# A change to a kernel

A Trainium2 kernel in raw Bass. Each change is traced through the code before it is run; then its result is given, and at the end why.

## The inputs

From the reference program:

~~~python
D_MODEL = 1024
BATCH = 1
SEQ = 256
DEPTH = 2
RMS_EPS = 1e-6
ROPE_THETA = 10000.0
ATTN_Q_BLOCK = 128
MLA_HEADS = 4
MLA_NOPE_DIM = 128
MLA_ROPE_DIM = 64
MLA_V_DIM = 128
MLA_QK_DIM = MLA_NOPE_DIM + MLA_ROPE_DIM
MLA_Q_RANK = 384
MLA_KV_RANK = 256
MLA_WIDTH = MLA_HEADS * MLA_V_DIM
DN_HEADS = 4
DN_HEAD_DIM = 128
DN_WIDTH = DN_HEADS * DN_HEAD_DIM
DN_CONV = 4
DN_CHUNK = 64
DIL_WINDOWS = (128, 512, 2048)
DIL_DILATIONS = (1, 4, 16)
DIL_GROUPS = 3
DIL_HEADS_PER_GROUP = 4
DIL_HEAD_DIM = 128
DIL_QKV_WIDTH = DIL_GROUPS * DIL_HEADS_PER_GROUP * DIL_HEAD_DIM
DIL_WIDTH = DIL_HEADS_PER_GROUP * DIL_HEAD_DIM
DIL_BLOCK = 128
N_BRANCHES = 3
BRANCH_WIDTH = 512
IN_SPLITS = (MLA_Q_RANK, MLA_KV_RANK + MLA_ROPE_DIM, MLA_WIDTH,
             3 * DN_WIDTH, DN_HEADS, DN_HEADS, DN_WIDTH,
             3 * DIL_QKV_WIDTH, DIL_WIDTH,
             N_BRANCHES * D_MODEL)
kernel_name = "hybrid_mla_gdn_dilated_gated_merge"
_drawn_inputs = setup_inputs
def setup_inputs(seed: int = 0) -> dict:
    key = jax.random.key(seed)
    ks = jax.random.split(key, 24)
    f32 = jnp.float32
    def normal(k, shape, fan_in):
        return jax.random.normal(k, shape, f32) * (fan_in ** -0.5)
    def gain(k, shape):
        return 1.0 + 0.02 * jax.random.normal(k, shape, f32)
    x = jax.random.normal(ks[0], (BATCH, SEQ, D_MODEL), f32)
    offsets = jax.random.randint(ks[1], (BATCH, 1), 0, 1024, dtype=jnp.int32)
    positions = jnp.arange(SEQ, dtype=jnp.int32)[None, :] + offsets
    dt = jnp.exp(jax.random.uniform(ks[14], (DEPTH, DN_HEADS), f32, math.log(1e-3), math.log(1e-1)))
    return {
        "x": x,
        "positions": positions,
        "norm_g": gain(ks[2], (DEPTH, D_MODEL)),
        "w_in": normal(ks[3], (DEPTH, D_MODEL, IN_WIDTH), D_MODEL),
        "mla_q_a_norm_g": gain(ks[4], (DEPTH, MLA_Q_RANK)),
        "mla_w_q_b": normal(ks[5], (DEPTH, MLA_Q_RANK, MLA_HEADS * MLA_QK_DIM), MLA_Q_RANK),
        "mla_kv_a_norm_g": gain(ks[6], (DEPTH, MLA_KV_RANK)),
        "mla_w_kv_b": normal(ks[7], (DEPTH, MLA_KV_RANK, MLA_HEADS * (MLA_NOPE_DIM + MLA_V_DIM)), MLA_KV_RANK),
        "mla_q_norm_g": gain(ks[8], (DEPTH, MLA_QK_DIM)),
        "mla_k_norm_g": gain(ks[9], (DEPTH, MLA_QK_DIM)),
        "dn_conv_w": normal(ks[10], (DEPTH, DN_CONV, 3 * DN_WIDTH), DN_CONV),
        "dn_a_log": jnp.log(jax.random.uniform(ks[11], (DEPTH, DN_HEADS), f32, 1.0, 16.0)),
        "dn_dt_bias": dt + jnp.log(-jnp.expm1(-dt)),
        "dn_out_norm_g": gain(ks[12], (DEPTH, DN_HEAD_DIM)),
        "dil_q_norm_g": gain(ks[13], (DEPTH, DIL_HEAD_DIM)),
        "dil_k_norm_g": gain(ks[15], (DEPTH, DIL_HEAD_DIM)),
        "w_branch": normal(ks[16], (DEPTH, N_BRANCHES, BRANCH_WIDTH, D_MODEL), BRANCH_WIDTH),
        "w_out": normal(ks[17], (DEPTH, D_MODEL, D_MODEL), D_MODEL),
    }
def setup_inputs(seed=0):
    import zlib
    import numpy as np
    out = dict(_drawn_inputs(seed))
    spreads = {}
    factors = {'norm_g': 3.564,
     'mla_q_a_norm_g': 8.0,
     'mla_kv_a_norm_g': 8.0,
     'mla_q_norm_g': 8.0,
     'mla_k_norm_g': 8.0,
     'dn_out_norm_g': 6.846,
     'dil_q_norm_g': 8.0,
     'dil_k_norm_g': 8.0}
    for name, (base, spread) in spreads.items():
        noise = np.random.default_rng([zlib.crc32(name.encode()), seed]).standard_normal(out[name].shape)
        drawn = base * np.exp(spread * noise) if base else spread * noise
        out[name] = __import__('jax').numpy.asarray(drawn.astype(out[name].dtype))
    for name, factor in factors.items():
        out[name] = (out[name] * factor).astype(out[name].dtype)
    return out
~~~

## The kernel

This version passes the check below. Parts that the changes do not touch are left out, as marked.

~~~python
from contextlib import ExitStack
import numpy as np
import concourse.bass as bass
from concourse import mybir
ALU = mybir.AluOpType
ACT = mybir.ActivationFunctionType
AX = mybir.AxisListType
F32 = mybir.dt.float32
F32R = mybir.dt.float32r
I32 = mybir.dt.int32
P = 128
NT = 2
# ... lines 13 to 16 left out
HD = 128
W = H * HD
# ... lines 19 to 22 left out
Q_RANK, KV_RANK, ROPE = 384, 256, 64
# ... lines 24 to 28 left out
SUB = 32
GROUPS_OF = 4
EACH = SUB // GROUPS_OF
SOLVE_FIRST, SOLVE_UNITS = 26, 8
# ... lines 33 to 39 left out
for _name, _n in (("q_lat", Q_RANK), ("kv_lat", KV_RANK + ROPE), ("z0", W), ("dn", 3 * W), ("ab", 2 * H),
                  ("z1", W), ("dil", 3 * GROUPS * W), ("z2", W), ("gate", BRANCHES * D)):
# ... lines 42 to 51 left out
def unit_list():
    def halves(what, i, n):
        return [(what, i, hf, KC // 2, n) for hf in range(2)]
    def merged(n, c):
        return (halves("z", n, W) if c == 0 else []) + halves("gate", 2 * n + c, 512) + [("branch", 2 * n + c, 0, W // P, 512)]
    us = halves("latkv", 0, KV_RANK + ROPE) + halves("latq", 0, Q_RANK + 2 * H) + halves("dn", 0, W)
    us += [("qb", j, 0, Q_RANK // P, 2 * QK) for j in range(2)] + halves("dn", 1, W)
    us += [("kvb", j, 0, KV_RANK // P, 4 * HD) for j in range(2)] + halves("dn", 2, W)
    dil = [halves("dil", i, W) for i in range(3 * GROUPS)]
# ... lines 61 to 77 left out
def solve_parts():
    rows = list(range(0, SUB - 1, 2))
    cuts = [round(len(rows) * n / SOLVE_UNITS) for n in range(SOLVE_UNITS + 1)]
    return [rows[a:b] for a, b in zip(cuts, cuts[1:])]
def step_table():
# ... lines 83 to 96 left out
    put(14, ("tr", "mkn", 0), ("tr", "mkn", 1), ("dn_cv", 1, 1), ("dn_bT", 0, 0), ("dn_bT", 0, 1), ("dn_ss", 0))
# ... lines 98 to 100 left out
    put(18, ("pv", "m", 1, 1), ("dn_bT", 1, 0), ("dn_bT", 1, 1), ("dn_ss", 1), ("m_out",), ("d_tables",))
    put(19, ("dn_bE", 1, 0))
    put(20, ("dn_bE", 1, 1))
    put(21, ("dn_cv", 2, 1))
    put(22, ("dn_th", 2), ("dn_silu", 2))
    put(23, ("dn_decay",), ("dn_bT", 2, 0), ("dn_bT", 2, 1))
    put(24, ("ahead",), ("dn_kkE",), ("dn_Uc",), ("dn_qkE",))
    put(25, ("dn_G",))
    for n, pairs in enumerate(solve_parts()):
        put(SOLVE_FIRST + n, ("dn_S", n))
    put(SOLVE_FIRST + SOLVE_UNITS, ("dn_T",), ("dn_wide",))
    put(36, ("dn_X",))
    put(37, ("dn_kd",), ("dn_TX",))
    put(38, ("dn_u", 0), ("dn_u", 1), ("dn_w",))
    put(40, ("dn_ds", 0))
    put(41, ("dn_ws", 1), ("dn_dec", 1))
    put(42, ("dn_ds", 1))
    put(43, ("dn_ws", 2), ("dn_dec", 2))
    put(44, ("dn_ds", 2))
    put(45, ("dn_ws", 3))
    put(46, ("dn_oc", 0), ("dn_oc", 1), ("dn_o", 0), ("dn_o", 1))
    put(47, ("dn_oss", 0), ("dn_oss", 1), ("dn_on",))
    for g in range(GROUPS):
        b = 20 + 6 * g
        put(b, ("d_rs", g, 0), ("d_rope", g, 0), *([("d_scale", g, 0)] if g in APART else []))
        put(b + 2, ("tr", "dq", 2 * g), ("tr", "dq", 2 * g + 1), ("d_rs", g, 1), ("d_rope", g, 1),
            ("d_scale", g, 1), *([("dn_row",), ("dn_kk",), ("dn_qk",)] if g == 0 else []))
# ... lines 128 to 164 left out
    for layer in range(DEPTH):
# ... lines 166 to 182 left out
def unit_bank(u, t):
    return t + {("latq", 0): 2, ("qb", 0): 2, ("dn", 1): 2, ("kvb", 1): 4, ("dn", 2): 2}.get(UNITS[u][:2], 0)
def banks(step):
# ... lines 186 to 202 left out
    if k == "dn_bT" and a[0] == 2:
        return [7 - a[1]]
    if k == "dn_bT":
# ... lines 206 to 208 left out
    if k in ("dn_u", "dn_oc"):
        return [2 + a[0]]
    if k == "dn_o":
        return [5 + a[0]]
    if k in ("dn_row", "dn_X"):
        return [2]
    if k == "dn_kk":
        return [3]
    if k == "dn_qk":
# ... lines 218 to 220 left out
    if k == "dn_TX":
        return [3]
    if k == "dn_ws":
        return [2]
    if k == "dn_ds":
# ... lines 226 to 245 left out
for _name, _n in (("ident", P), ("inv", ROPE // 2 + HD // 2),
                  ("inv_n", GROUPS), ("inv_d", 1), ("inv_hd", 1), ("inv_rope", 1), ("eps", 1), ("eps_hd", 1), ("half", 1), ("q_scale", 1),
                  ("qk_scale", 1), ("power", 1), ("chunk", 2), ("one", 1), ("tri", P), ("same", P), ("not_tri", CH), ("first", SUB * EACH), ("mask_m", 2 * P), ("mask_0", 2 * P), *[(f"mask_{a}", P) for a in APART]):
# ... lines 249 to 261 left out
def shape_tables():
# ... lines 263 to 273 left out
    row, column = np.divmod(np.arange(SUB * EACH)[None, :], EACH)
    put("first", row == column * GROUPS_OF + i % SUB // EACH)
# ... lines 276 to 288 left out
def hybrid_trunk(nc, x, positions, norm_g, w_in, mla_q_a_norm_g, mla_w_q_b, mla_kv_a_norm_g, mla_w_kv_b,
                 mla_q_norm_g, mla_k_norm_g, dn_conv_w, dn_a_log, dn_dt_bias, dn_out_norm_g,
                 dil_q_norm_g, dil_k_norm_g, w_branch, w_out, tables, out):
    with ExitStack() as ctx:
# ... lines 293 to 309 left out
        z = v3(sb("z", NT * W)[:, :], NT)
        dn = sb("dn", 10 * NT * W)
# ... lines 312 to 314 left out
        def dnbuf(i):
            return v3(dn[:, i * NT * W:(i + 1) * NT * W], NT)
        def heads(ap):
            return ap.rearrange("p (h d) -> p h d", h=H)
        def chunked(i, j):
            a = i * NT * W + j * NT * H * CH
            return dn[:, a:a + NT * H * CH].rearrange("p (t h c) -> p t h c", t=NT, h=H)
# ... lines 322 to 324 left out
        th = dnbuf(2)
        kbg = dnbuf(7)
        kdec = dnbuf(8)
        vb = dnbuf(9)
        def compact(i, j, k, n=1):
            a = i * NT * W + j * NT * H * CH + k * NT * H * SUB
            return dn[:, a:a + n * NT * H * SUB].rearrange("p (b c) -> p b c", c=SUB)
        d_Dt, X = chunked(0, 0), compact(0, 1, 0)
# ... lines 333 to 341 stand in the diff
        U_n, TT_n = (v.rearrange("p t h c -> p (t h) c") for v in (d_U, d_TT))
        wT, vnew = dnbuf(1), dnbuf(5)
        wT_c = wT.rearrange("p t (h c i) -> p (t h) c i", h=H, c=2)
        def half_rows(c, i):
            return slice(c * CH + i * SUB, c * CH + (i + 1) * SUB)
        def columns(i, j):
            return dn[:, i * NT * W + j * W:i * NT * W + (j + 1) * W]
        kd = [columns(0, 0), columns(2, 0), kdec[:, 1, :]]
# ... lines 350 to 378 left out
        m_o = [mq.rearrange("p t n -> p (t n)")[:, t * W:(t + 1) * W] for t in range(NT)]
# ... lines 380 to 413 left out
        def const(name):
            a, n = TAB[name]
            return tab[:, a:a + n]
# ... lines 417 to 421 left out
        ident = const("ident")
# ... lines 423 to 426 left out
        def over_heads(ap):
            return ap.unsqueeze(1).broadcast_to([P, H, ap.shape[-1]])
        def per_head(ap, n=HD, h=H):
            return ap.unsqueeze(2).broadcast_to([P, h, n])
# ... lines 431 to 443 left out
        def full(step, layer, i=0):
            b = banks(step)[i]
            return bank_full[b], OPEN + TURN[(layer, step, b)] + 1
        def free(step, layer, i=0):
            b = banks(step)[i]
            return bank_free[b], OPEN + TURN[(layer, step, b)]
        def taken(step, layer, i=0):
            b = banks(step)[i]
            return bank_free[b], OPEN + TURN[(layer, step, b)] + 1
        def part(engine, step):
            key = f"{engine}_{step[0]}"
            if key not in part_done:
                part_done[key] = sem(key)
            return part_done[key]
        def after(engine, step, layer):
            return part(engine, step), PLACE[(layer, step)] + 1
# ... lines 460 to 470 left out
        def block_taken(u, layer, t=1):
# ... lines 472 to 487 left out
        def sources(u, p, layer):
# ... lines 489 to 502 left out
            c = {"latkv": lambda: COL["kv_lat"], "dn": lambda: COL["dn"] + i * W, "z": lambda: COL[f"z{i}"],
                 "gate": lambda: COL["gate"] + i * 512,
                 "dil": lambda: COL["dil"] + (i % 3) * GROUPS * W + (i // 3) * W}[what]()
# ... lines 506 to 508 left out
        def _(sp):
            def to_parity(pairs, done):
                for dst, src in pairs:
# ... lines 512 to 517 left out
            for layer in range(DEPTH):
                for u in range(NU):
                    what, i, hf, nk, n = UNITS[u]
                    for p in range(PIECES):
# ... lines 522 to 526 left out
                        for c, src in sources(u, p, layer):
                            sp.dma_start(dst[:, :, c:c + src.shape[-1]], src).then_inc(raw_loaded[q % RAW], 16)
# ... lines 529 to 534 left out
                    if u == ROOTS_BEHIND:
                        sp.wait_ge(*after("gpsimd", ("norm",), layer))
                        to_parity([(roots_par.unsqueeze(3), roots.unsqueeze(3))], roots_moved)
                    if u == SUMS_BEHIND:
                        sp.wait_ge(*taken(("pv", 0, 1, 0), layer))
                        to_parity([(og[0].unsqueeze(1), og[2].unsqueeze(1)), (nmx[:, 1].unsqueeze(1), nmx[:, 0].unsqueeze(1)),
                                   (den[:, 1].unsqueeze(1), den[:, 0].unsqueeze(1))], sums_moved)
                    if u == 1:
                        if layer > 0:
                            sp.wait_ge(*after("gpsimd", ("d_tables",), layer - 1))
                        for name, src in (("a_log", dn_a_log), ("dt", dn_dt_bias), ("mk", mla_k_norm_g), ("mq", mla_q_norm_g),
                                          ("dq", dil_q_norm_g), ("dk", dil_k_norm_g), (f"dn{layer}", dn_out_norm_g)):
                            v = src[layer]
                            sp.dma_start(gains(name), v.unsqueeze(0).broadcast_to([P, v.shape[0]])).then_inc(gains_loaded, 16)
# ... lines 549 to 555 left out
        def _(pe):
            mm, tr = nc.tensor.matmul, nc.tensor.transpose
            def unit(step, layer):
# ... lines 559 to 573 left out
                def by_feature(hi, lo, a, k, first, last):
                    for f in range(2):
                        o = ps[b][:, f * S:(f + 1) * S]
                        c = slice((2 * t + f) * P, (2 * t + f + 1) * P)
                        mm(o, hi[:, k, c], src[0][:, a, :], start=first and f == 0, stop=False, skip_group_check=True)
# ... lines 579 to 581 left out
                for p in range(PIECES):
# ... lines 583 to 589 left out
                    for k in range(k1 - k0):
                        a = at_k + k0 + k
                        if what == "dn":
                            last = by_feature(hi, lo, a, k, starts and p == k == 0, ends(u, p) and k == k1 - k0 - 1)
                            continue
# ... lines 595 to 666 left out
            def sc(step, layer):
# ... lines 668 to 674 left out
                for n, h in enumerate(range(H) if t == 0 or a in APART else (2 * j, 2 * j + 1)):
                    if a in APART:
                        last = mm(ps[b][:, n * P:(n + 1) * P], dqT[:, h, tok], dkT[:, h, tok], start=True, stop=True)
                        continue
# ... lines 679 to 711 left out
            def dn_gc(step, layer):
# ... lines 713 to 716 left out
                for i, w in enumerate((const("tri"), const("same"), const("chunk")[:, 0:1].broadcast_to([P, P]),
                                       const("chunk")[:, 1:2].broadcast_to([P, P]))):
# ... lines 719 to 729 left out
            def dn_row(step, layer):
                blocks(step, layer, 0, lambda o, t, h, c, r: mm(o, g_[r, t, h:h + 1].broadcast_to([CH, CH]), const("tri")[r, r], start=True, stop=True))
            def rstd_row(step, layer):
# ... lines 733 to 735 left out
                for t in range(NT):
                    last = mm(ps[b][:, t * P:(t + 1) * P], rstd[:, t:t + 1].broadcast_to([P, P]), ident, start=True, stop=True)
                last.then_inc(bank_full[b], 1)
            def dn_bT(step, layer):
# ... lines 740 to 745 left out
            def dn_kk(step, layer):
                pe.wait_ge(*after("vector", ("dn_silu", 1), layer))
                blocks(step, layer, 0, lambda o, t, h, c, r: mm(o, chunk_of(kT, t, h, c), chunk_of(kT, t, h, c), start=True, stop=True))
            def dn_qk(step, layer):
                pe.wait_ge(*after("vector", ("dn_silu", 1), layer))
                blocks(step, layer, 0, lambda o, t, h, c, r: mm(o, chunk_of(kT, t, h, c), chunk_of(qT, t, h, c), start=True, stop=True))
            def across(b, product):
                for n in range(NT * H):
                    for c in range(2):
                        lo, hi = half_rows(c, 0), half_rows(c, 1)
                        last = product(ps[b][:, n * SUB:(n + 1) * SUB], n, lo, hi)
                return last
            def dn_X(step, layer):
                b = banks(step)[0]
                pe.wait_ge(*after("vector", ("dn_T",), layer))
                pe.wait_ge(*free(step, layer))
                across(b, lambda o, n, lo, hi: mm(o[hi, :], U_n[lo, n, SUB:CH], d_T[lo, n, :], start=True, stop=True)).then_inc(bank_full[b], 1)
            def dn_TX(step, layer):
                b = banks(step)[0]
                pe.wait_ge(*taken(("dn_X",), layer))
                pe.wait_ge(*free(step, layer))
                across(b, lambda o, n, lo, hi: mm(o[lo, :], X[hi, n, :], d_Tt[hi, n, :], start=True, stop=True)).then_inc(bank_full[b], 1)
            def dn_u(step, layer):
                t = step[1]
                wait_taken(step, layer, ("dn_bT", 2, t))
                pe.wait_ge(*taken(("dn_TX",), layer))
                pe.wait_ge(*after("scalar", ("dn_wide",), layer))
                pe.wait_ge(*after("vector", ("dn_wide",), layer))
# ... lines 774 to 791 left out
            def dn_ds(step, layer):
# ... lines 793 to 797 left out
                else:
                    wait_taken(step, layer, ("dn_ws", c))
                four(step, layer, lambda o, h: mm(o, kd[c][:, h * P:(h + 1) * P], hd(vnew, t, h), start=True, stop=True))
            def dn_ws(step, layer):
# ... lines 802 to 807 left out
                wait_taken(step, layer, ("dn_ds", c - 1))
                four(step, layer, lambda o, h: mm(o, hd(wT, t, h), states[c][:, h * P:(h + 1) * P], start=True, stop=True))
            def dn_oc(step, layer):
                t = step[1]
                wait_taken(step, layer, ("dn_qk",))
                pe.wait_ge(*taken(("dn_ws", 2 * t + 1), layer))
# ... lines 814 to 820 left out
            def dn_o(step, layer):
                t = step[1]
                wait_taken(step, layer, ("dn_ds", 2 * t))
# ... lines 824 to 855 left out
        def _(act):
            av = nc.scalar.activation
            def own_next(ins, layer):
                seen["scalar"] += 1
                ins.then_inc(own["scalar"], 1)
                act.wait_ge(own["scalar"], seen["scalar"])
# ... lines 862 to 960 left out
            def split_hi(step, layer, k0, dst, scale, n=2):
                act.wait_ge(*full(step, layer))
                for j in range(n):
                    to = dst[0][:, k0 + j]
                    src = ps[banks(step)[0]][:, j * S:(j + 1) * S]
                    last = av(to, src if len(to.shape) == 2 else v3(src, NT), ACT.Copy, scale=scale(k0 + j))
# ... lines 967 to 1008 left out
            def dn_decay(step, layer):
                act.wait_ge(*after("vector", ("dn_row",), layer))
                av(d_Dt, d_Dt, ACT.Exp).then_inc(part("scalar", step), 1)
            def dn_Uc(step, layer):
                act.wait_ge(*taken(("dn_kk",), layer))
                for c in range(2):
                    for i in range(2):
                        r = half_rows(c, i)
                        last = act.copy(d_Uc[r], U_n[r, :, i * SUB:(i + 1) * SUB])
                last.then_inc(part("scalar", step), 1)
            def dn_wide(step, layer):
                act.wait_ge(*after("vector", ("dn_T",), layer))
                for c in range(2):
                    for i in range(2):
                        r = half_rows(c, i)
                        last = act.copy(TT_n[r, :, i * SUB:(i + 1) * SUB], d_Tt[r])
                last.then_inc(part("scalar", step), 1)
            def dn_kd(step, layer):
                act.wait_ge(*full(("dn_X",), layer))
                act.wait_ge(*taken(("dn_qk",), layer))
                for c, src in enumerate((kdec[:, 0, :], kdec[:, 0, :], kdec[:, 1, :])):
                    last = av(kd[c], src, ACT.Copy, scale=const("chunk")[:, c % 2:c % 2 + 1])
# ... lines 1031 to 1036 left out
            def dn_th(step, layer):
                if step[1] > 0:
                    act.wait_ge(*after("scalar", ("dn_ss", step[1] - 1), layer))
                act.wait_ge(*after("vector", ("dn_cv", step[1], 1), layer))
                av(th, conv[step[1]], ACT.Tanh).then_inc(part("scalar", step), 1)
            def dn_ss(step, layer):
                i = step[1]
                for t in range(NT):
                    act.wait_ge(*full(("dn_bT", i, t), layer))
                    b = banks(("dn_bT", i, t))[0]
# ... lines 1047 to 1050 left out
            def copies(step, layer):
# ... lines 1052 to 1057 left out
                if k == "tr":
                    what = a[0]
                    if what == "mkp":
                        for e in range(2):
                            last = av(mkpT[:, e, :], src[:, 0:S], ACT.Copy, scale=const("chunk")[:, e:e + 1])
# ... lines 1063 to 1110 left out
            parts = {"prep": prep, "d_first": d_first, "evict": evict, "evict_z": evict, "norm": norm, "q_sq": q_sq, "k_sq": k_sq, "xT": xT, "mT": mT, "latT": latT, "yT": yT_step, "lat_norm": lat_norm,
                     "dn_ea": dn_ea, "rstd_row": rstd_row_copy, "dn_g0": dn_g0, "dn_gc": dn_gc, "dn_decay": dn_decay, "dn_kd": dn_kd, "dn_Uc": dn_Uc, "dn_wide": dn_wide, "dn_w": dn_w, "dn_th": dn_th, "dn_ss": dn_ss, "pv": pv, "soft": soft, "d_c0": d_c0,
# ... lines 1113 to 1115 left out
            for r0, src in ((PRM_CONV, dn_conv_w.rearrange("l j (f p) -> (j f) l p", p=P)), (PRM_LAT, mla_q_a_norm_g.rearrange("l (c p) -> c l p", p=P)),
                            (PRM_LAT + Q_RANK // P, mla_kv_a_norm_g.rearrange("l (c p) -> c l p", p=P))):
                act.dma_start(v3(prm_rows[r0:r0 + src.shape[0], :], DEPTH), src).then_inc(start["rows_loaded"], 16)
            act.wait_ge(start["tab_first"], 16)
            av(ea[:, 0:1], const("half"), ACT.Sin)
# ... lines 1121 to 1137 left out
        def _(dve):
            tt, ts, stt = nc.vector.tensor_tensor, nc.vector.tensor_scalar, nc.vector.scalar_tensor_tensor
            def own_next(ins, layer):
                seen["vector"] += 1
                ins.then_inc(own["vector"], 1)
                dve.wait_ge(own["vector"], seen["vector"])
# ... lines 1144 to 1154 left out
            def evict(step, layer):
                u = step[1]
                what, i, hf, nk, n = UNITS[u]
                if what == "z":
                    for t in range(NT):
                        dve.wait_ge(z_tanh[t], layer * BRANCHES + (A, C, B).index(i) + 1)
                        stt(z[:, t, :], z[:, t, :], 1.0, ps[t][:, 0:n], ALU.add, ALU.mult).then_inc(bank_free[t], 1)
                elif what == "branch":
# ... lines 1163 to 1165 left out
                    for t in range(NT):
                        dve.wait_ge(*full(bank_unit(u, t), layer))
                        dst = mixed[:, t, (i % 2) * n:(i % 2 + 1) * n] if i // 2 == A else gate[:, t, :]
                        ins = stt(dst, gate[:, t, :], 1.0, ps[t][:, 0:n], ALU.add, ALU.mult)
                        ins.then_inc(bank_free[t], 1)
                        if step[0] == "evict_last":
# ... lines 1172 to 1174 left out
                            ins = tt(m, m, gate[:, t, :], ALU.add)
                    if step[0] == "evict_last":
                        ins.then_inc(part("vector", step), 1)
                elif what == "dn":
                    if i == 0:
                        dve.wait_ge(*taken(("rstd_row",), layer))
                    for j in range(2):
                        b = unit_bank(u, j)
                        dve.wait_ge(*full(bank_unit(u, j), layer))
                        tt(mix[i][:, 2 * j:2 * j + 2, :], v3(ps[b][:, :], 2), row_of_roots.unsqueeze(1).broadcast_to([P, 2, S]), ALU.mult)\
                            .then_inc(bank_free[b], 1)
                elif what == "out":
                    for t in range(NT):
                        dve.wait_ge(*full(bank_unit(u, t), layer))
                        c = slice(i * n, (i + 1) * n)
                        tt(xs[:, t, c], xs[:, t, c], ps[t][:, 0:n], ALU.add).then_inc(bank_free[t], 1)
            def split_lo(step, layer, k0, dst, scale, n=2):
                b = banks(step)[0]
                dve.wait_ge(*after("scalar", step, layer))
                for j in range(n):
                    to, src = dst[1][:, k0 + j], ps[b][:, j * S:(j + 1) * S]
                    last = stt(to, src if len(to.shape) == 2 else v3(src, NT), scale(k0 + j), dst[0][:, k0 + j].bitcast(F32),
# ... lines 1197 to 1207 left out
            def dn_g0(step, layer):
                dve.wait_ge(gains_loaded, (layer + 1) * (7 * 16))
                dve.wait_ge(*block_taken(unit_of("latq", 0), layer))
                own_next(tt(a1, ab[:, :, 0:H], gains("dt").unsqueeze(1).broadcast_to([P, NT, H]), ALU.add), layer)
                stt(na, a1, -1.0, a1, ALU.mult, ALU.min).then_inc(part("vector", step), 1)
            def dn_g1(step, layer):
                dve.wait_ge(*after("scalar", ("dn_g0",), layer))
                own_next(stt(rl, a1, 0.0, lnp, ALU.max, ALU.add), layer)
                ts(beta, bt, 0.5, 0.5, ALU.mult, ALU.add)
                stt(g_, rl, -1.0, ea.unsqueeze(1).broadcast_to([P, NT, H]), ALU.mult, ALU.mult).then_inc(part("vector", step), 1)
# ... lines 1218 to 1226 left out
            def per_chunk(ap):
                return ap.unsqueeze(3).broadcast_to([P, NT, H, CH])
            def flat_heads(ap):
                return ap.rearrange("p t h c -> p (t h) c")
            def over_blocks(ap):
                return ap.unsqueeze(1).broadcast_to([P, NT * H, CH])
            def dn_row(step, layer):
# ... lines 1234 to 1237 left out
                stt(flat_heads(d_Dt), flat_heads(d_Dt), 0.0, over_blocks(const("not_tri")), ALU.min, ALU.add).then_inc(part("vector", step), 1)
            def dn_cv(step, layer):
# ... lines 1240 to 1242 left out
                dve.wait_ge(*block_taken(unit_of("dn", i), layer, j))
# ... lines 1244 to 1249 left out
                for k in range(1, CONV):
                    for n in range(2):
                        y = feat[i][:, 2 * j + n, k:S]
                        ins = stt(y, mix[i][:, 2 * j + n, 0:S - k], tap(k, n), y, ALU.mult, ALU.add)
# ... lines 1254 to 1256 left out
            def dn_silu(step, layer):
                i = step[1]
                dve.wait_ge(*after("scalar", ("dn_th", i), layer))
                stt(conv[i], th, 1.0, conv[i], ALU.add, ALU.mult).then_inc(part("vector", step), 1)
            def dn_bT(step, layer):
# ... lines 1262 to 1266 left out
            def dn_bE(step, layer):
                _, i, t = step
                b = banks(("dn_bT", i, t))[0]
                if t == 0:
                    dve.wait_ge(*after("gpsimd", ("dn_ss", 1), layer))
                dve.wait_ge(*full(("dn_bT", i, t), layer))
# ... lines 1273 to 1276 left out
            def dn_decay(step, layer):
                dve.wait_ge(*after("gpsimd", ("dn_ss", 1), layer))
                dve.wait_ge(*after("scalar", step, layer))
                tt(d_Dt, d_Dt, per_chunk(rk), ALU.mult).then_inc(part("vector", step), 1)
            def dn_kk(step, layer):
                b = banks(("dn_kk",))[0]
                dve.wait_ge(*after("vector", ("dn_decay",), layer))
                dve.wait_ge(*full(("dn_kk",), layer))
                tt(d_U, chunk_bank(b), d_Dt, ALU.mult).then_inc(bank_free[b], 1)
            def dn_qk(step, layer):
                b = banks(("dn_qk",))[0]
                dve.wait_ge(*full(("dn_qk",), layer))
                tt(Aqk, chunk_bank(b), d_Dt, ALU.mult).then_inc(bank_free[b], 1)
            def dn_G(step, layer):
                dve.wait_ge(*after("scalar", ("dn_Uc",), layer))
                if layer == 0:
                    dve.wait_ge(start["tab_loaded"], 16)
                blocks_of = d_Uc.rearrange("p n i -> p i n").unsqueeze(2).broadcast_to([P, SUB, GROUPS_OF, NT * H])
# ... lines 1295 to 1317 stand in the diff
                dve.wait_ge(*full(step, layer))
                factor = per_head(brk.rearrange("p t h -> p (t h)"), SUB, NT * H)
                for c in range(2):
                    r = half_rows(c, 1)
                    last = tt(X[r], small_bank(b)[r], factor[r], ALU.mult)
                last.then_inc(bank_free[b], 1)
            def small_bank(b):
                return ps[b][:, 0:NT * H * SUB].rearrange("p (b c) -> p b c", c=SUB)
            def dn_TX(step, layer):
                b = banks(step)[0]
                dve.wait_ge(*full(step, layer))
                for c in range(2):
                    r = half_rows(c, 0)
                    last = ts(TT_n[r, :, SUB:CH], small_bank(b)[r], -1.0, None, ALU.mult)
                last.then_inc(bank_free[b], 1)
            def dn_wide(step, layer):
                for c in range(2):
                    last = nc.vector.memset(TT_n[half_rows(c, 1), :, 0:SUB], 0.0)
                last.then_inc(part("vector", step), 1)
            def dn_ws(step, layer):
# ... lines 1338 to 1342 left out
            def dn_ds(step, layer):
# ... lines 1344 to 1348 left out
                else:
                    dve.wait_ge(*after("gpsimd", ("dn_dec", c), layer))
                    tt(states[c + 1], states[c + 1], ps[b][:, :], ALU.add).then_inc(bank_free[b], 1)
            def dn_oc(step, layer):
# ... lines 1353 to 1356 left out
            def dn_o(step, layer):
                t = step[1]
                b = banks(step)[0]
                dve.wait_ge(*taken(("dn_oc", t), layer))
                dve.wait_ge(*full(step, layer))
                r = slice(CH if t == 0 else 0, P)
                for h in range(H):
                    o = o_sb[r, t, h * P:(h + 1) * P]
                    last = stt(o, ps[b][r, h * P:(h + 1) * P], rqg[r, t, h:h + 1], o, ALU.mult, ALU.add)
                last.then_inc(bank_free[b], 1)
            def dn_oss(step, layer):
                t = step[1]
                dve.wait_ge(*after("gpsimd", ("dn_o", t), layer))
                nc.vector.tensor_reduce(oss[:, t, :], heads(o_sq[:, t, :]), AX.X, ALU.add).then_inc(part("vector", step), 1)
# ... lines 1371 to 1377 left out
            def k_norm(step, layer):
                dve.wait_ge(*after("gpsimd", ("k_rs",), layer))
                dve.wait_ge(*after("gpsimd", ("m_tables",), layer))
                for t in range(NT):
                    for h in range(H):
                        k = kv[:, t, h * 2 * HD:h * 2 * HD + HD]
                        last = stt(k, k, hrs[:, t, 2 * H + h:2 * H + h + 1], gains("mk")[:, 0:HD], ALU.mult, ALU.mult)
                last.then_inc(part("vector", step), 1)
            def sc(step, layer):
# ... lines 1387 to 1389 left out
                m = const(f"mask_{a}") if a in APART else const(f"mask_{a}")[:, (1 - t) * P:2 * P]
# ... lines 1391 to 1395 left out
                tt(Sc[t][:, hs, 0:nk], ps[b][:, :].rearrange("p (h k) -> p h k", k=nk), m.unsqueeze(1).broadcast_to([P, n, nk]), ALU.add)\
                    .then_inc(bank_free[b], 1)
            def soft(step, layer):
# ... lines 1399 to 1401 left out
                if a in APART:
                    own_next(nc.vector.tensor_reduce(mx[:, n, t, :], Sc[t][:, :, 0:P], AX.X, ALU.max), layer)
                    ts(nmx[:, n, t, :], mx[:, n, t, :], -1.0, None, ALU.mult).then_inc(part("vector", step), 1)
                    return
                own_next(nc.vector.tensor_reduce(mx[:, n, t, :], Sc[t], AX.X, ALU.max), layer)
                dve.wait_ge(*after("gpsimd", ("q_rs",) if a == "m" else ("d_rs", a, 0), layer))
                root = hrs[:, t, 0:H] if a == "m" else d_root[d_slot(3 * a)][:, t, :]
                stt(nmx[:, n, t, :], mx[:, n, t, :], -1.0, root, ALU.mult, ALU.mult).then_inc(part("vector", step), 1)
# ... lines 1410 to 1424 left out
            def d_rope(step, layer):
# ... lines 1426 to 1434 left out
                tt(g4, s4, rg[name][0].unsqueeze(2).broadcast_to([P, NT, H, HD]), ALU.mult)
                own_next(tt(s4, s4, rg[name][1].unsqueeze(2).broadcast_to([P, NT, H, HD]), ALU.mult), layer)
                n = HD // 2
                x, v = (b.rearrange("p t (h d) -> p (t h) d", h=H) for b in (gate, stg))
                tt(x[:, :, 0:n], x[:, :, 0:n], v[:, :, n:HD], ALU.add)
                tt(x[:, :, n:HD], x[:, :, n:HD], v[:, :, 0:n], ALU.add).then_inc(part("vector", step), 1)
# ... lines 1441 to 1446 left out
            def d_c0(step, layer):
# ... lines 1448 to 1451 left out
                tt(c3, row(cmax).unsqueeze(1).broadcast_to([P, GROUPS, NT * H]), n3, ALU.subtract).then_inc(part("vector", step), 1)
            def d_c1(step, layer):
                dve.wait_ge(*after("scalar", ("d_c0",), layer))
                own_next(tt(e3, c3, d3, ALU.mult), layer)
                own_next(tt(row(csum), e3[:, 0, :], e3[:, 1, :], ALU.add), layer)
                own_next(tt(row(csum), row(csum), e3[:, 2, :], ALU.add), layer)
                own_next(nc.vector.reciprocal(row(csum), row(csum)), layer)
                dve.wait_ge(*roots_there(layer))
                own_next(tt(csum, csum, hrstd_par.unsqueeze(2).broadcast_to([P, NT, H]), ALU.mult), layer)
                tt(c3, c3, row(csum).unsqueeze(1).broadcast_to([P, GROUPS, NT * H]), ALU.mult).then_inc(part("vector", step), 1)
# ... lines 1462 to 1466 left out
            def d_add(step, layer):
                dve.wait_ge(*after("vector", ("d_sum",), layer))
                dve.wait_ge(*after("scalar", ("d_first",), layer))
                dve.wait_ge(*taken(("pv", 2, 1, 0), layer))
                tt(og[0], og[0], og[1], ALU.add)
                o = og[2].rearrange("p t (h d) -> p (t h) d", h=H)
                tt(o, o, per_head(c3[:, 2, :], h=NT * H), ALU.mult).then_inc(part("vector", step), 1)
            def d_out(step, layer):
                dve.wait_ge(*after("vector", ("d_add",), layer))
                own_next(tt(og[0], og[0], og[2], ALU.add), layer)
                dve.wait_ge(*block_taken(unit_of("z", C), layer))
# ... lines 1478 to 1484 stand in the diff
            dve.wait_ge(start["tab_first"], 16)
            n_start = [0]
            def next_start(ins):
                n_start[0] += 1
                ins.then_inc(start["angle_step"], 1)
                dve.wait_ge(start["angle_step"], n_start[0])
            raw_angle = flat.rearrange("p (t n) -> p t n", t=NT)
            def pair(v):
                return v.rearrange("p (i n) -> p i n", i=2)
            next_start(nc.vector.tensor_copy(pos_f, pos_i[:, :]))
            for t in range(NT):
                last = ts(raw_angle[:, t, :], const("inv"), pos_f[:, t:t + 1], None, ALU.mult)
            next_start(last)
            for i in range(2):
                last = ts(turns[:, i * NT * half:(i + 1) * NT * half], flat, 1.0 / TWO_PI, 0.25 * i, ALU.mult, ALU.add)
            next_start(last)
            next_start(ts(turns, turns, ROUND, None, ALU.add))
            next_start(ts(turns, turns, ROUND, None, ALU.subtract))
            for n, part_ in enumerate(TWO_PI_PARTS):
                old = pair(angle) if n else flat.unsqueeze(1).broadcast_to([P, 2, NT * half])
                next_start(stt(pair(angle), pair(turns), -part_, old, ALU.mult, ALU.add))
            cosines = angle[:, NT * half:]
            next_start(ts(cosines, cosines, 0.5 * np.pi, None, ALU.add))
# ... lines 1508 to 1513 left out
            first = {ROPE: 0, HD: ROPE // 2}
            for n in (ROPE, HD):
                for i, (o, f) in enumerate(((NT * half, 1.0), (0, 1.0))):
                    v = angle[:, o:o + NT * half].rearrange("p (t n) -> p t n", t=NT)[:, :, first[n]:first[n] + n // 2]
# ... lines 1518 to 1524 left out
        def _(pool):
            tt = nc.gpsimd.tensor_tensor
            def tc(dst, src, name, op):
                c = const(name)
                for _ in range(len(src.shape) - 2):
                    c = c.unsqueeze(1)
                return tt(dst, src, c.broadcast_to(list(src.shape)), op)
            def own_next(ins, layer):
                seen["gpsimd"] += 1
                ins.then_inc(own["gpsimd"], 1)
                pool.wait_ge(own["gpsimd"], seen["gpsimd"])
            def inverse_root(dst, src, scale, layer):
                own_next(nc.gpsimd.tensor_scalar(dst, src, scale, EPS, ALU.mult, ALU.add), layer)
                return tc(dst, dst, "power", ALU.pow)
            def evict(step, layer):
                u = step[1]
                what, i, hf, nk, n = UNITS[u]
                for t in range(NT):
                    pool.wait_ge(*taken(bank_unit(u, t), layer))
                    m = mixed[:, t, (i % 2) * n:(i % 2 + 1) * n]
                    last = tt(m, m, gate[:, t, :], ALU.add)
# ... lines 1546 to 1550 left out
            def tables_of(names, step, layer):
                for name in names:
                    n = ROPE if name[0] == "m" else HD
                    gn = gains(name)[:, -n:]
                    for i in range(2):
                        last = tt(rg[name][i], rot[n][i], gn.unsqueeze(1).broadcast_to([P, NT, n]), ALU.mult)
# ... lines 1557 to 1567 left out
            def lat_norm(step, layer):
                pool.wait_ge(*after("scalar", step, layer))
                own_next(tc(lrs, lss, "eps", ALU.add), layer)
                tc(lrs, lrs, "power", ALU.pow).then_inc(part("gpsimd", step), 1)
            def rotate(v, name, h, scale, t, layer, made=()):
                x, y = (gate[:, t, i * H * ROPE:(i * H + h) * ROPE].rearrange("p (h d) -> p h d", h=h) for i in range(2))
                c, s = (rg[name][i][:, t, :].unsqueeze(1).broadcast_to([P, h, ROPE]) for i in range(2))
# ... lines 1575 to 1578 left out
                for dst in made or (x,):
                    tt(dst[:, :, 0:n], x[:, :, 0:n], y[:, :, n:ROPE], ALU.add)
                    last = tt(dst[:, :, n:ROPE], x[:, :, n:ROPE], y[:, :, 0:n], ALU.add)
                return last
            def kpe(step, layer):
                pool.wait_ge(*after("gpsimd", ("lat_norm",), layer))
                pool.wait_ge(*full(("latT", 2), layer))
                for t in range(NT):
                    v, w = (lat[:, t, Q_RANK + KV_RANK - i * ROPE:Q_RANK + KV_RANK + (1 - i) * ROPE].unsqueeze(1) for i in range(2))
                    last = rotate(v, "mk", 1, per_head(lrs[:, t, 2:3], ROPE, 1), t, layer, (v, w))
                last.then_inc(part("gpsimd", step), 1)
            def q_rs(step, layer):
# ... lines 1591 to 1593 left out
                own_next(tc(squares, squares, "eps", ALU.add), layer)
# ... lines 1595 to 1611 left out
            def dn_ss(step, layer):
                i = step[1]
                pool.wait_ge(*after("scalar", step, layer))
                if i == 0:
                    for t in range(NT):
                        pool.sem_inc(bank_free[banks(("dn_bT", i, t))[0]], 1)
                r = (rq, rk)[i]
                own_next(tc(r, ssd[i], "eps", ALU.add), layer)
                own_next(tc(r, r, "power", ALU.pow), layer)
                if i == 0:
                    own_next(tc(rq, rq, "q_scale", ALU.mult), layer)
                    last = tt(rqg, rq, egc, ALU.mult)
                else:
                    tt(rkbg, rk, begc, ALU.mult)
# ... lines 1626 to 1631 stand in the diff
                e = eS[:, c // 2, (c % 2) * H:(c % 2 + 1) * H]
                tt(heads(states[c + 1]), heads(states[c]), per_head(e), ALU.mult).then_inc(part("gpsimd", step), 1)
            def dn_o(step, layer):
                t = step[1]
                pool.wait_ge(*taken(step, layer))
                tt(o_sq[:, t, :], o_sb[:, t, :], o_sb[:, t, :], ALU.mult).then_inc(part("gpsimd", step), 1)
            def dn_on(step, layer):
                pool.wait_ge(*after("vector", ("dn_oss", 1), layer))
                own_next(inverse_root(ors, oss, 1.0 / HD, layer), layer)
                o = o_sb.rearrange("p t (h d) -> p (t h) d", h=H)
                tt(o, o, gains(f"dn{layer}").unsqueeze(1).broadcast_to([P, NT * H, HD]), ALU.mult)
                tt(ors, ors, hrstd.unsqueeze(2).broadcast_to([P, NT, H]), ALU.mult).then_inc(part("gpsimd", step), 1)
            def d_rs(step, layer):
# ... lines 1645 to 1652 left out
                if k == 0:
                    own_next(tc(r, ss, "eps_hd", ALU.add), layer)
# ... lines 1655 to 1664 left out
                last.then_inc(part("gpsimd", step), 1)
            def prep(step, layer):
                _, u, p = step
                what, i, hf, nk, n = UNITS[u]
                q = piece_at(layer, u, p)
                if q != ASIDE:
                    return
                k0, k1 = piece(nk, p)
                pool.wait_ge(raw_loaded[q % RAW], 16 * RAW_AT[q])
# ... lines 1674 to 1680 stand in the diff
            pool.wait_ge(start["tab_first"], 16)
            for layer, step in ORDER:
                if step[0] in parts:
                    parts[step[0]](step, layer)
def kernel(**inputs):
    import concourse.bacc as bacc
    from concourse.bass_utils import run_bass_kernel_spmd
    names = ["x", "positions", "norm_g", "w_in", "mla_q_a_norm_g", "mla_w_q_b", "mla_kv_a_norm_g", "mla_w_kv_b",
             "mla_q_norm_g", "mla_k_norm_g", "dn_conv_w", "dn_a_log", "dn_dt_bias", "dn_out_norm_g",
# ... lines 1690 to 1693 left out
    args = [nc.dram_tensor(f"in_{name}", a.shape, mybir.dt.from_np(a.dtype), kind="ExternalInput").ap() for name, a in arrays.items()]
    args.append(nc.dram_tensor("out", arrays["x"].shape, F32, kind="ExternalOutput").ap())
# ... lines 1696 to 1698 left out
~~~

## The check

Each version is built for the chip and then run in the instruction-level simulator with its race detector on. The run must end, and the outputs must be finite and agree with the reference within bounds. A version can fail by a data race, a semaphore race, a deadlock, NaN or inf, wrong values, a read of memory that it has not written, or a refusal by the build. The simulator fills memory that was never written with NaN and refuses most reads of bytes that still belong to an earlier tile.

## Change 1, to the kernel above

~~~diff
--- before.py
+++ after.py
@@ -333,9 +333,8 @@
         d_Uc = compact(1, 0, 1)
         d_T, d_Tt = compact(1, 1, 0), compact(1, 1, 1)
         g_L = dn[:, 5 * NT * W:5 * NT * W + SUB * SUB].rearrange("p (m i) -> p m i", m=SUB)
-        planes = [dn[:, a * NT * W:a * NT * W + 3 * SUB * EACH].rearrange("p (c i j) -> p c i j", c=3, i=SUB) for a in (3, 6)]
-        g_T = [v[:, 0, :, :] for v in planes]
-        g_rows = [v.rearrange("p (a k) j -> p a k j", k=4)[:, :, 2:4, :] for v in g_T]
+        planes = dn[:, 3 * NT * W:3 * NT * W + 2 * SUB * EACH].rearrange("p (c i j) -> p c i j", c=2, i=SUB)
+        g_T = dn[:, 6 * NT * W:6 * NT * W + SUB * EACH].rearrange("p (i j) -> p i j", i=SUB)
         g_b = dn[:, 6 * NT * W + W:7 * NT * W][:, W - SUB:W]
         d_U, Aqk = chunked(2, 0), chunked(2, 1)
         d_TT = chunked(3, 0)
@@ -1295,23 +1294,10 @@
                 nc.vector.transpose(g_L.rearrange("p m i -> p i m"), blocks_of)
                 own_next(nc.vector.transpose(g_b, brk.rearrange("p t h -> p (t h)").unsqueeze(1).broadcast_to([P, GROUPS_OF, NT * H])), layer)
                 stt(g_L, g_L, -1.0, g_b.unsqueeze(1).broadcast_to([P, SUB, SUB]), ALU.mult, ALU.mult)
-                for v in g_T:
-                    last = nc.vector.tensor_copy(v, const("first").rearrange("p (i j) -> p i j", i=SUB))
-                own_next(last, layer)
-            def dn_S(step, layer):
-                for k in solve_parts()[step[1]]:
-                    j, v = k // GROUPS_OF + 1, k // 2 % 2
-                    old, new = g_T[v], g_T[1 - v]
-                    own_next(stt(old[:, k + 1, 0:j], old[:, k, 0:j], g_L[:, k, k + 1:k + 2], old[:, k + 1, 0:j], ALU.mult, ALU.add), layer)
-                    if k + 2 == SUB:
-                        continue
-                    shape = [P, 2, SUB - k - 2, j]
-                    own_next(tt(planes[v][:, 1:3, k + 2:, 0:j], g_L[:, k:k + 2, k + 2:].unsqueeze(3).broadcast_to(shape),
-                                old[:, k:k + 2, 0:j].unsqueeze(2).broadcast_to(shape), ALU.mult), layer)
-                    own_next(nc.vector.tensor_reduce(new[:, k + 2:, 0:j], planes[v][:, :, k + 2:, 0:j].rearrange("p c i j -> p i j c"), AX.X, ALU.add), layer)
+                nc.vector.tensor_copy(g_T, const("first").rearrange("p (i j) -> p i j", i=SUB)).then_inc(part("vector", step), 1)
             def dn_T(step, layer):
-                own_next(nc.vector.tensor_copy(g_rows[0], g_rows[1]), layer)
-                own_next(nc.vector.transpose(d_T.rearrange("p n (j r) -> p j r n", r=GROUPS_OF), g_T[0].rearrange("p i j -> p j i")), layer)
+                dve.wait_ge(*after("gpsimd", ("dn_S", SOLVE_UNITS - 1), layer))
+                own_next(nc.vector.transpose(d_T.rearrange("p n (j r) -> p j r n", r=GROUPS_OF), g_T.rearrange("p i j -> p j i")), layer)
                 nc.vector.transpose(d_Tt.rearrange("p n i -> p (n i)"), d_T.rearrange("p n j -> p (n j)")).then_inc(part("vector", step), 1)
             def dn_X(step, layer):
                 b = banks(step)[0]
@@ -1478,7 +1464,7 @@
                 tt(z, z, og[0], ALU.mult).then_inc(part("vector", step), 1)
             parts = {"prep": prep, **dict.fromkeys(("evict", "evict_z", "evict_first", "evict_branch", "evict_last"), evict), "xT": xT, "mT": mT, "latT": latT, "yT": yT_step, "dn_g0": dn_g0,
                      "dn_g1": dn_g1, "dn_gc": dn_gc, "dn_row": dn_row, "dn_cv": dn_cv, "dn_silu": dn_silu,
-                     "dn_bT": dn_bT, "dn_bE": dn_bE, "dn_decay": dn_decay, "dn_kkE": dn_kk, "dn_qkE": dn_qk, "dn_G": dn_G, "dn_S": dn_S, "dn_T": dn_T, "dn_X": dn_X, "dn_TX": dn_TX, "dn_wide": dn_wide, "dn_ws": dn_ws, "dn_ds": dn_ds, "dn_oc": dn_oc, "dn_o": dn_o, "dn_oss": dn_oss,
+                     "dn_bT": dn_bT, "dn_bE": dn_bE, "dn_decay": dn_decay, "dn_kkE": dn_kk, "dn_qkE": dn_qk, "dn_G": dn_G, "dn_T": dn_T, "dn_X": dn_X, "dn_TX": dn_TX, "dn_wide": dn_wide, "dn_ws": dn_ws, "dn_ds": dn_ds, "dn_oc": dn_oc, "dn_o": dn_o, "dn_oss": dn_oss,
                      "b_out": b_out, "k_norm": k_norm, "sc": sc, "soft": soft,
                      "pv": pv, "m_out": m_out, "d_rope": d_rope, "d_c0": d_c0, "d_c1": d_c1, "d_sum": d_sum, "d_add": d_add, "d_out": d_out}
             dve.wait_ge(start["pos_loaded"], 16)
@@ -1626,6 +1612,29 @@
                     tt(brk, rk, beta, ALU.mult)
                     last = tt(rkd, rk, edec, ALU.mult)
                 last.then_inc(part("gpsimd", step), 1)
+            def dn_S(step, layer):
+                if step[1] == 0:
+                    pool.wait_ge(*after("vector", ("dn_G",), layer))
+                else:
+                    pool.wait_ge(*after("gpsimd", ("dn_S", step[1] - 1), layer))
+                pairs = solve_parts()[step[1]]
+                for k in pairs:
+                    j = k // GROUPS_OF + 1
+                    near = planes[:, 0, k + 1:k + 2, 0:j]
+                    own_next(tt(near, g_T[:, k:k + 1, 0:j], g_L[:, k, k + 1:k + 2].unsqueeze(2).broadcast_to([P, 1, j]), ALU.mult), layer)
+                    last = tt(g_T[:, k + 1:k + 2, 0:j], g_T[:, k + 1:k + 2, 0:j], near, ALU.add)
+                    if k + 2 == SUB:
+                        continue
+                    own_next(last, layer)
+                    shape = [P, SUB - k - 2, j]
+                    for c in range(2):
+                        last = tt(planes[:, c, k + 2:, 0:j], g_L[:, k + c, k + 2:].unsqueeze(2).broadcast_to(shape), g_T[:, k + c, 0:j].unsqueeze(1).broadcast_to(shape), ALU.mult)
+                    for c in range(2):
+                        own_next(last, layer)
+                        last = tt(g_T[:, k + 2:, 0:j], g_T[:, k + 2:, 0:j], planes[:, c, k + 2:, 0:j], ALU.add)
+                    if k != pairs[-1]:
+                        own_next(last, layer)
+                last.then_inc(part("gpsimd", step), 1)
             def dn_dec(step, layer):
                 c = step[1]
                 pool.wait_ge(*taken(("dn_ds", c - 1), layer))
@@ -1674,7 +1683,7 @@
                 nc.gpsimd.tensor_copy(view(w_hi, q % SPLIT, k1 - k0, n), view(raw, q % RAW, k1 - k0, n)).then_inc(start["aside_hi"], 1)
             parts = {"prep": prep, "evict_branch": evict, "norm": norm, "m_tables": m_tables, "d_tables": d_tables, "lat_norm": lat_norm, "kpe": kpe,
                      "q_rs": q_rs, "q_rope": q_rope, "k_rs": k_rs, "dn_gc": dn_gc,
-                     "dn_ss": dn_ss,
+                     "dn_ss": dn_ss, "dn_S": dn_S,
                      "dn_dec": dn_dec, "dn_o": dn_o, "dn_on": dn_on, "d_rs": d_rs, "d_scale": d_scale}
             for s in (*bank_free, *bank_full):
                 pool.sem_inc(s, OPEN)
~~~

### Trace

1. The diff, in order.
 - Views: `planes` becomes one view at dn slot 3, 2·32·8 = 512 floats. `g_T` becomes one view at slot 6, 256 floats. `g_rows` goes.
 - Vector `dn_G`: one copy of `first` into `g_T`, with an increment of `vector_dn_G`.
 - Vector `dn_S` is removed, and so is its entry in that engine's `parts`.
 - `dn_T`: waits on `gpsimd_dn_S`, drops the `g_rows` copy and transposes `g_T`.
 - Pool `dn_S` is added with its entry. It uses `g_T`, `g_L`, `planes`, `own["gpsimd"]` and `gpsimd_dn_S`. No PSUM bank is touched.

2. Extents. NT·W = 1024. `planes` covers dn floats 3072 to 3583. `g_T` covers 6144 to 6399. `g_b` is the last 32 floats of slot 6, 7136 to 7167. `g_L` is 32·32 = 1024 floats, all of slot 5. None of these overlap. `d_TT = chunked(3, 0)` also begins at 3072 and has 2·4·64 = 512 floats, so it coincides with `planes`; step 8 takes that up. No allocation grows.

3. Is `dn_G` complete for the other engine? The order is two transposes, `own_next`, `stt(g_L, ...)`, then `tensor_copy(g_T, ...).then_inc(part("vector", step), 1)`. Pool reads both `g_L` and `g_T`, while only the copy increments. The Trainium skill describes the Vector queue as strict FIFO and says the next operation does not start until the pipe empties, except where it is not held. Its stale-read warning concerns a following reader with no semaphore. Here the reader waits for the later instruction's completion. `dn_g1` has the same shape: `beta` comes first and only the later `g_` write increments. The copy covers 256 floats and starts in the quadrant where its predecessor starts, so it can overlap that one's tail but it ends after it. This closes.

4. Semaphore counts. `after` returns `PLACE[(layer, step)] + 1` on the sem of the step's name. `dn_G` runs once per layer and increments once. `dn_S` has SOLVE_UNITS = 8 steps per layer. `rows` is 0, 2, ..., 30, 16 entries, and the cuts are 0, 2, ..., 16, so each unit has two k's: [0,2], [4,6], ..., [28,30]. Each call must increment once.
 - Unit 0, k=0: the final add goes through `own_next` because 0 != 2. At k=2 the final add is left untouched and gets `last.then_inc(part("gpsimd", step), 1)`.
 - Unit 7, k=28: `own_next` on the final add. At k=30, `k + 2 == SUB` takes `continue` before `own_next(last, layer)`, and the row-31 add receives the part increment.
 So there is one increment per call and no instruction carries both. PLACE's definition is left out, but passing calls such as `after("scalar", ("dn_ss", step[1] - 1), layer)` use it for several steps of one name. Successive increments are ordered by the wait on the preceding unit, and across layers through `dn_T` and the next `dn_G`. No two increments can exchange places at a wait.

5. Pool hazards, first trip, k=0, j=1. Is every read held?
 - `near` = planes[:,0,1:2,0:1] is written, then `own_next`.
 - Row 1 of `g_T` is added to from `near`, then `own_next`.
 - Two multiplies write planes 0 and 1, rows 2 to 31, reading `g_T` rows 0 and 1.
 - The second loop: `own_next` on the c=1 multiply, add plane 0; `own_next` on that add, add plane 1; then `own_next`, as k=2 follows.
 The add of plane 0 needs the c=0 multiply, and the wait is for c=1. By the Trainium skill each Q7 core is FIFO, and completion needs all eight cores, so the c=0 work is done when c=1 completes. In addition, every access stays in its own partition, so no core reads another core's partitions. The increment at completion orders the pair.
 For k=2, `near` is plane 0 row 3. Its earlier reader was the plane 0 add, which has been waited for. The unit ends with the plane 1 add; unit 1 waits for it through `after("gpsimd", ("dn_S", 0), layer)`.

6. Middle and last trips. At k=14, j=4: `near` is row 15, four columns, and `shape` is [P, 16, 4]. The `g_L[:, 14 + c, 16:]` operand is [P,16] → [P,16,1] broadcast, and the `g_T` operand is [P,4] → [P,1,4] broadcast. Both match the output. At k=28, j=8: `shape` = [P,2,8], rows 30 and 31. At k=30, j=8: `near` is row 31 and nothing more. `g_T[:, k:k+1, 0:j]` and `g_L[:, k, k+1:k+2].unsqueeze(2)` broadcast to [P,1,j] agree with `near`. All indices are in bounds.

7. Are the values the same as before? The old code updated row k+1, formed two products and reduced old plane plus products into the other buffer. The new code adds the same products in place. Addends and order match. Is the limit 0:j still wide enough? `first` has its one at row = 4·column + group. Row k or k+1 with even k has nonzeros only in columns up to k//4, hence j = k//4+1. Columns beyond j keep the initial `first`, as needed. The old two buffers left rows 2 and 3 of each four in `g_T[1]`, and `g_rows[0] <- g_rows[1]` gathered them. With one buffer every finished row already lies in `g_T`, so dropping that copy loses nothing. Plane 0 is no longer the accumulator; both planes are scratch, and each element is written before it is read (k+2: written, k+2: read).

8. `dn_T` and what follows. It waits for unit 7, so all writes of `g_T` and reads of `planes` and `g_L` are over. Then `d_T` is transposed from `g_T`, `own_next`, `d_Tt`. The Vector `memset` of `TT_n` in `dn_wide` overwrites the `planes` bytes, but sits behind that wait on its queue. The Scalar `dn_wide` waits for `vector` `dn_T`, hence for Pool. The Vector `TT_n` write in `dn_TX` also comes later. `vnew`, which reuses `g_L`, comes with `dn_u`, further on still.

9. Are the bytes free when Pool first writes `planes`? Unit 0 waits for `dn_G`. The old `dn_G` already wrote 3072 to 3327 (`g_T[0]`), and the old first `dn_S` wrote the rest without any cross-engine wait of its own. Pool inherits what Vector had waited for by the end of `dn_G`. A wait hidden between `dn_G` (slot 25) and `dn_S` 0 (slot 26) could matter; the lines that fill those slots are partly left out. The previous layer's readers of `TT_n` lie long before. No printed line touches slots 3, 5 or 6 between.

10. Could Pool's new waits form a cycle? Pool walks ORDER; unit 0 waits for slot 25, `dn_T` at slot 34 waits for unit 7 at slot 33. Printed Pool waits (`dn_ss`, `dn_on`, `dn_dec`, `evict`) name steps at or before their own place. All edges point backward in ORDER, so no cycle appears.

11. Operands. Pool's inputs and outputs are SBUF, mult and add with broadcast inputs, the form used elsewhere in its code (`rotate`). PSUM is not touched. Two named semaphores are added, `vector_dn_G` and `gpsimd_dn_S`; the total cannot be formed, and the Trainium skill gives 256 per core.

12. Forecast. The riskiest new access is Pool reading `g_L` and `g_T` just written by Vector, closed by `pool.wait_ge(*after("vector", ("dn_G",), layer))`. The return is closed by the wait at the head of `dn_T`. The remaining doubt is in omitted lines around slots 25 and 26 and the semaphore total. A pass is expected.

Verdict before the run: it passes the check (chance of passing: 88 in 100).

### Result

The version passed the check. It also gave the right result on a Trainium2 chip.

## Why change 1 passed

A near version deadlocked:

~~~text
DeadlockException: Deadlock detected!
simulate(): machine quiescent with 63 timeline(s) still parked — deadlock:
  core 0 I-2110: parked on SemWait { wait: SyncWait { sync_type: semaphore, id: 138, ant_name: Some("lo_done"), wait_mode: sem_ge_imm, wait_value: Some(74), wait_reg: None }, receive_overhead_ns: 29 }
  core 0 I-2127: parked on DeviceA
~~~

From that version to this one:

~~~diff
--- before.py
+++ after.py
@@ -1616,5 +1616,8 @@
                 if step[1] == 0:
                     pool.wait_ge(*after("vector", ("dn_G",), layer))
-                for k in solve_parts()[step[1]]:
+                else:
+                    pool.wait_ge(*after("gpsimd", ("dn_S", step[1] - 1), layer))
+                pairs = solve_parts()[step[1]]
+                for k in pairs:
                     j = k // GROUPS_OF + 1
                     near = planes[:, 0, k + 1:k + 2, 0:j]
@@ -1630,7 +1633,7 @@
                         own_next(last, layer)
                         last = tt(g_T[:, k + 2:, 0:j], g_T[:, k + 2:, 0:j], planes[:, c, k + 2:, 0:j], ALU.add)
-                    own_next(last, layer)
-                if step[1] == SOLVE_UNITS - 1:
-                    last.then_inc(part("gpsimd", step), 1)
+                    if k != pairs[-1]:
+                        own_next(last, layer)
+                last.then_inc(part("gpsimd", step), 1)
             def dn_dec(step, layer):
                 c = step[1]
~~~

The easiest place to break is the count on `gpsimd_dn_S`. `after` waits for `PLACE[(layer, step)] + 1`. `dn_T` waits for `("dn_S", SOLVE_UNITS - 1)`, the eighth of eight steps per layer. PLACE's definition is left out, but `after("scalar", ("dn_ss", step[1] - 1), layer)` relies on it counting a name's steps in order. The rule, from the code, is one increment per step of a name. The line that keeps it is the unconditional `last.then_inc(part("gpsimd", step), 1)`, once per unit, so layer 0 reaches 8.

The near version increments only under `if step[1] == SOLVE_UNITS - 1`. Its semaphore reaches 1 in layer 0 while `dn_T` asks for 8, so Vector stops there. The message shows I-2110 parked on `lo_done` at 74 and never names `gpsimd_dn_S`; that wait is likely a downstream victim, 63 timelines being parked.

The data order also holds. Each dependent Pool pair is split by `own_next`, each later unit waits for the previous one, `dn_G` is awaited before the first Pool read, and `dn_T` waits for the last unit. The `if k != pairs[-1]` guard leaves the final add free for the part increment, and k=30, taking `continue`, reaches that same line. The single `g_T` makes the removed `g_rows` copy needless.

The trace in hindsight. The forecast was right. Step 4 decided it: 16 rows in eight units of two, one part increment per unit, which is exactly what the near version lacks. Step 9 is false in part: "the old first `dn_S` wrote the rest". For k=0 it wrote only column 0 of rows 2 to 31 in each product plane, so 30 of the 256 floats from 3328 to 3583; the product planes of k=2 lie in slot 6. The bytes were still free, as the run shows. Step 4's reading of PLACE and step 9's account of slots 25 and 26 rested on left-out lines. The passing build settles the semaphore total, and the run settles the absence of a cycle.

To carry over. When a multi-step part moves to another engine and its waits use a per-step count such as `PLACE + 1`, check that every step, not only the last, increments that name's semaphore exactly once, including on paths that leave the loop body by `continue`.
